# A change to a kernel

A Trainium2 kernel in Tile. Each change is traced through the code before it is run; then its result is given, and at the end why.

## The inputs

From the reference program:

~~~python
D_MODEL = 1024
BATCH = 1
SEQ = 1024
DEPTH = 1
CHUNK = 64
N_META = 16
ATTN_HEADS = 8
ATTN_HEAD_DIM = 64
ATTN_WIDTH = ATTN_HEADS * ATTN_HEAD_DIM
Q_BLOCK = 128
SSM_WIDTH = 512
SSM_GROUP = 16
SSM_GROUPS = SSM_WIDTH // SSM_GROUP
SSM_STATE = 64
D_FF = 2816
CONV_WIDTH = 3
RMS_EPS = 1e-6
SPLITS = (ATTN_WIDTH, 2 * ATTN_WIDTH, 3 * ATTN_WIDTH, 3 * ATTN_WIDTH + ATTN_HEADS,
          3 * ATTN_WIDTH + ATTN_HEADS + SSM_WIDTH)
IN_WIDTH = 3 * ATTN_WIDTH + ATTN_HEADS + SSM_WIDTH + 2 * D_MODEL
kernel_name = "hybrid_fox_s5_convffn_meta"
_drawn_inputs = setup_inputs
def setup_inputs(seed: int = 0) -> dict:
    key = jax.random.key(seed)
    ks = jax.random.split(key, 24)
    f32 = jnp.float32
    n = lambda k, shape, s: jax.random.normal(k, shape, f32) * s
    L = DEPTH
    log_dt = jax.random.uniform(ks[13], (L, SSM_GROUPS), f32, math.log(1e-3), math.log(1e-1))
    lam_im = jnp.broadcast_to(math.pi * jnp.arange(SSM_STATE, dtype=f32), (L, SSM_GROUPS, SSM_STATE))
    return {
        "x": jax.random.normal(ks[0], (BATCH, SEQ, D_MODEL), f32),
        "meta_tokens": n(ks[1], (N_META, D_MODEL), 1.0),
        "norm_mix_g": 1.0 + n(ks[2], (L, D_MODEL), 0.02),
        "w_in": n(ks[3], (L, D_MODEL, IN_WIDTH), D_MODEL ** -0.5),
        "b_forget": 2.0 + n(ks[4], (L, ATTN_HEADS), 0.5),
        "w_attn_out": n(ks[5], (L, ATTN_WIDTH, D_MODEL), ATTN_WIDTH ** -0.5),
        "ssm_lambda_re": -0.5 + n(ks[6], (L, SSM_GROUPS, SSM_STATE), 0.01),
        "ssm_lambda_im": lam_im + n(ks[7], (L, SSM_GROUPS, SSM_STATE), 0.01),
        "ssm_b_re": n(ks[8], (L, SSM_GROUPS, SSM_STATE, SSM_GROUP), (2 * SSM_GROUP) ** -0.5),
        "ssm_b_im": n(ks[9], (L, SSM_GROUPS, SSM_STATE, SSM_GROUP), (2 * SSM_GROUP) ** -0.5),
        "ssm_c_re": n(ks[10], (L, SSM_GROUPS, SSM_GROUP, SSM_STATE), SSM_STATE ** -0.5),
        "ssm_c_im": n(ks[11], (L, SSM_GROUPS, SSM_GROUP, SSM_STATE), SSM_STATE ** -0.5),
        "ssm_d": n(ks[12], (L, SSM_WIDTH), 1.0),
        "ssm_log_dt": log_dt,
        "w_glu": n(ks[14], (L, SSM_WIDTH, 2 * D_MODEL), SSM_WIDTH ** -0.5),
        "w_o": n(ks[15], (L, D_MODEL, D_MODEL), D_MODEL ** -0.5),
        "norm_ffn_g": 1.0 + n(ks[16], (L, D_MODEL), 0.02),
        "w_ffn_up": n(ks[17], (L, D_MODEL, 2 * D_FF), D_MODEL ** -0.5),
        "ffn_conv_w": n(ks[18], (L, CONV_WIDTH, 2 * D_FF), CONV_WIDTH ** -0.5),
        "ffn_conv_b": n(ks[19], (L, 2 * D_FF), 0.01),
        "w_ffn_down": n(ks[20], (L, D_FF, D_MODEL), D_FF ** -0.5),
        "norm_final_g": 1.0 + n(ks[21], (D_MODEL,), 0.02),
    }
def setup_inputs(seed=0):
    import zlib
    import numpy as np
    out = dict(_drawn_inputs(seed))
    spreads = {}
    factors = {'norm_mix_g': 6.29,
     'ssm_lambda_re': 8.0,
     'ssm_lambda_im': 2.953,
     'ssm_b_re': 4.144,
     'ssm_b_im': 4.179,
     'ssm_c_re': 4.199,
     'ssm_c_im': 4.172,
     'ssm_log_dt': 3.037,
     'norm_ffn_g': 4.012,
     'ffn_conv_b': 8.0,
     'norm_final_g': 2.747}
    for name, (base, spread) in spreads.items():
        noise = np.random.default_rng([zlib.crc32(name.encode()), seed]).standard_normal(out[name].shape)
        drawn = base * np.exp(spread * noise) if base else spread * noise
        out[name] = __import__('jax').numpy.asarray(drawn.astype(out[name].dtype))
    for name, factor in factors.items():
        out[name] = (out[name] * factor).astype(out[name].dtype)
    return out
~~~

## The kernel

This version passes the check below. Parts that the changes do not touch are left out, as marked.

~~~python
import math
from contextlib import ExitStack
import concourse.bass as bass
import concourse.tile as tile
from concourse import mybir
from concourse.masks import make_identity
from concourse._compat import with_exitstack
F = mybir.dt.float32
R = mybir.dt.float32r
I32 = mybir.dt.int32
BF = mybir.dt.bfloat16
AF = mybir.ActivationFunctionType
ALU = mybir.AluOpType
AX = mybir.AxisListType
PSUM = bass.MemoryType.PSUM
DRAM = bass.MemoryType.DRAM
P = 128
D = 1024
KD = D // P
META = 16
SEQ = 1024
L = META + SEQ
H = 8
DH = 64
AW = H * DH
SW = 512
G = 32
GC = 16
NS = 64
DFF = 2816
NFF = DFF // P
EPS = 1e-6
T0 = META - 2
LQ = L - T0
CH = 8
NCH = L // CH
GQ = G // 4
BLK = [(0, 272), (272, 384), (656, 384)]
QBLK = [(0, 342), (342, 342), (684, 342)]
TILES = [(0, META)] + [(META + P * i, P) for i in range(SEQ // P)]
@with_exitstack
def block_kernel(ctx, tc, x, meta, g1, w_q, w_k, w_v, w_f, w_u, w_g, b_f, w_ao, lam_d, bw_d, cw_d,
# ... lines 43 to 46 left out
    V, S, GP, PE, SY = nc.vector, nc.scalar, nc.gpsimd, nc.tensor, nc.sync
    def pool(stack, name, bufs=1, side=None, **k):
        return stack.enter_context(
            tc.tile_pool(name=name, bufs=bufs, side=side, reuse_waits="tile", **k))
# ... lines 51 to 56 left out
    def mm_ps():
        mm_n[0] += 1
        if mm_n[1] and mm_n[0] % 4 == 0:
            return po_ps()
        return pp.tile([P, 512], F, tag="mm", name="mm", bufs=3)
    def po_ps():
        return pp.tile([P, 512], F, tag="po", name="po", bufs=1)
    def s_ps(name="sp"):
        return pp.tile([P, 512], F, tag="sp", name=name, bufs=2)
    alt = [0]
    def st_ps():
        alt[0] ^= 1
        return s_ps() if alt[0] else t_ps()
    def t_ps(name="tp"):
        return pp.tile([P, 512], F, tag="tp", name=name, bufs=2)
    ident = cp.tile([P, P], F, name="ident")
    make_identity(nc, ident)
    nhalf = cp.tile([P, 1], F, name="nhalf")
    V.memset(nhalf, -0.5)
    one = cp.tile([P, 1], F, name="one")
    V.memset(one, 1.0)
    u_d = dp.tile([SW // P, P, P // GC, NCH], F, name="u_d")
    y_d = dp.tile([SW // P, P, P // GC, NCH], F, name="y_d")
    g_d = dp.tile([2 * D, LQ], F, name="g_d")
    m_d = dp.tile([D, LQ], F, name="m_d")
    f_d = dp.tile([H, L], F, name="f_d")
    l_d = dp.tile([H, L], F, name="l_d")
    o_d = dp.tile([AW, L], F, name="o_d")
    h_d = dp.tile([SEQ, D], F, name="h_d")
    a_d = dp.tile([DFF, SEQ], F, name="a_d")
    t_d = {p: dp.tile([DFF // 2, 512], F, name=f"t_d{p}") for p in (1, 2, 3, 5)}
    def stack(pl, t, n, s_=None):
        if s_ is None:
            s_ = pl.tile([P, KD, 64], R, tag="stk", name="stk")
        GP.memset(s_.bitcast(F), 0.0)
        for o, src in ((0, xhi), (32, xlo)):
            GP.tensor_copy(s_[:, :, o:o + n], src[:, :, t:t + n].bitcast(F))
        return s_
    def stacked(ps, s_, whi, wlo):
        for i in range(KD):
            PE.matmul(ps[:64], s_[:, i], whi[:, i], start=(i == 0), stop=False)
            PE.matmul(ps[:64], s_[:, i], wlo[:, i], start=False, stop=(i == KD - 1))
    def after(inst, first):
        tc.add_manual_dep(inst.ins, first.ins.name, mybir.DependencyInfo(
            mybir.DependencyClass.NoSync, mybir.DependencyReason.DATA), reason="order")
    def split_lo(eng, out_, src, hi):
        return eng.tensor_tensor(out_, src, hi.bitcast(F), ALU.subtract)
    def wchunk(src, k, eng=None, act=False, adds=False):
        raw = wp.tile([P, k, P], F, tag="raw", name="raw", padded_shape=[P, KD, P])
        (GP if act else SY).dma_start(raw, src)
        hi = wp.tile([P, k, P], R, tag="whi", name="whi", padded_shape=[P, KD, P])
        lo = wp.tile([P, k, P], R, tag="wlo", name="wlo", padded_shape=[P, KD, P])
# ... lines 109 to 118 left out
    def dense_steps(ps, whi, wlo, ahi, alo, k):
        for i in range(k):
            yield PE.matmul(ps, whi[:, i, :], ahi[:, i], start=(i == 0), stop=False)
            yield PE.matmul(ps, whi[:, i, :], alo[:, i], start=False, stop=False)
            yield PE.matmul(ps, wlo[:, i, :], ahi[:, i], start=False, stop=(i == k - 1))
    def dense(*a):
        run(dense_steps(*a))
    def run(gen):
        for _ in gen:
            pass
    def norm_rows(pl, src, n, gB, xs, sq=None):
        if sq is None:
            sq = pl.tile([P, D], BF, tag="sq", name="sq")
        ss = pl.tile([P, 1], F, tag="ss", name="ss", bufs=3)
        sq_ = S.activation(sq[:n], src, AF.Square, accum_out=ss[:n])
        va = pl.tile([P, 1], F, tag="vr", name="vr", bufs=3)
        V.tensor_scalar(va[:n], ss[:n], 1.0 / D, EPS, ALU.mult, ALU.add)
        rs = pl.tile([P, 1], F, tag="rs", name="rs", bufs=3)
        GP.tensor_tensor(rs[:n], va[:n], nhalf[:n], ALU.pow)
        scaled = V.scalar_tensor_tensor(out=xs[:n], in0=src, scalar=rs[:n], in1=gB[:n], op0=ALU.mult, op1=ALU.mult)
        return sq_, scaled
# ... lines 140 to 152 left out
    def m_ps():
        return pp.tile([P, 512], F, tag="mm", name="mm", bufs=3)
    def parts(B, pieces, shift):
        return [(n, p0, shift + p0, [[t_[:, :, p0:p0 + n] for t_ in b] for b in B]) for p0, n in pieces]
    def seven(pl, A, kh, pieces, top, bot, one_by_one=False):
# ... lines 158 to 161 left out
        for n, l_, r_, B in pieces:
            if isinstance(pl, list):
                c1, u2, u3 = (t_[:, :n] for t_ in pl[len(st)])
            else:
                c1, u2, u3 = (pl.tile([P, wide], F, tag=tag, name=tag, bufs=2)[:, :n] for tag in ("c1", "u2", "u3"))
            st.append(dict(n=n, c1=c1, u2=u2, u3=u3, l=slice(l_, l_ + n), r=slice(r_, r_ + n), B=B))
        def prod(q, key, bank, a, b):
            joins = bank is None
            if not joins:
                q[key] = bank()[:, :q["n"]]
            ps, b = q[key], q["B"][b]
            for i in range(kh):
                bh, bl = (t_[:, i] for t_ in b)
                PE.matmul(ps, a[0][:, i], bh, start=(i == 0 and not joins), stop=False, skip_group_check=True)
                PE.matmul(ps, a[0][:, i], bl, start=False, stop=False, skip_group_check=True)
                PE.matmul(ps, a[1][:, i], bh, start=False, stop=(i == kh - 1), skip_group_check=True)
            return ps
        def add(to, a, b):
            V.tensor_tensor(to, a, b, ALU.add)
# ... lines 181 to 189 left out
    def weight_forms(a11, a12, a21, a22, combine, split_q):
        A11 = split_q(a11)
        s3 = combine(a11, a21, ALU.subtract)
        s2 = combine(a22, s3, ALU.subtract)
        S2, A12, S3 = split_q(s2), split_q(a12), split_q(s3)
        s4 = combine(a12, s2, ALU.subtract)
        s1 = combine(a21, a22, ALU.add)
        S1, A22, S4 = split_q(s1), split_q(a22), split_q(s4)
        return [A11, S3, S2, S1, A12, A22, S4]
    turn = [0]
    def rot():
        turn[0] += 1
        return (t_ps, s_ps, t_ps, s_ps, po_ps)[turn[0] % 5]()
    xp = pool(ctx, "feat", side="left")
    xhi = xp.tile([P, KD, L], R, name="xhi")
    xlo = xp.tile([P, KD, L], R, name="xlo")
# ... lines 206 to 209 left out
    g1B = sp.tile([P, D], F, tag="pc1", name="g1B")
    uc = {}
    uraw = [wp.tile([P, KD, P], F, tag="raw", name="uraw") for _ in range(2)]
    uraw += [sp.tile([P, KD, P], F, tag="Tm", name="uraw", bufs=2) for _ in range(2)]
    for tag, shape, n in (("U", [P, D], 2), ("ta", [P, GQ // 2, NCH], 1), ("tb", [P, GQ // 2, NCH], 1),
                          ("sm", [P, G], 1), ("usb", [P, CH, NCH], 2), *((t_, [P, CH, NCH], 1) for t_ in
                          ("pc0", "psn0", "pc1", "psn1")), ("sy", [P, D], 3), ("Gm", [P, D], 2)):
        sp.tile(shape, F, tag=tag, name=tag, bufs=n)
    def u_weights(m):
        hi = wp.tile([P, KD, P], R, tag="whi", name="whi")
        lo = wp.tile([P, KD, P], R, tag="wlo", name="wlo")
        for j in range(2):
            sl = slice(4 * j, 4 * j + 4)
            S.copy(hi[:, sl], uraw[m][:, sl])
            split_lo(V, lo[:, sl], uraw[m][:, sl], hi[:, sl])
        uc[m] = hi, lo
    xm = sp.tile([META, D], F, tag="tq", name="xm", bufs=3)
# ... lines 227 to 229 left out
    xts = [sp.tile([P, D], F, tag=tag, name="xt", bufs=n) for tag, n in (("sy", 3), ("Gm", 2), ("Wi", 2), ("U", 2))
# ... lines 231 to 241 left out
    sq1 = sp.tile([P, D], BF, tag="psn1", name="sq")
# ... lines 243 to 260 left out
    def u_proj(m0):
        us = {}
        for m in (m0, m0 + 1):
            if m not in uc:
                u_weights(m)
            us[m] = sp.tile([P, CH, NCH], F, tag="usb", name="usb", bufs=2)
        order = [(b, m) for b in BLK for m in (m0, m0 + 1)]
# ... lines 268 to 276 left out
    def begin(q):
        ssm_tables(q)
        chains[q] = ssm_chain(q)
        next(chains[q])
# ... lines 281 to 290 left out
    okeep = {}
    def gate_chunk(i, pl, tanh):
        whi, wlo = wchunk(w_g[i], KD, GP, act=not tanh, adds=not tanh)
        if tanh:
            gs = pl.tile([P, LQ], F, tag="gs", name="gs", bufs=1)
        for t, n in QBLK:
# ... lines 297 to 301 left out
            else:
                gs = pl.tile([P, LQ // 3], F, tag="gs", name="gs", bufs=2)
# ... lines 304 to 317 left out
    fraw = fp.tile([P, KD, H], F, name="fraw")
    wf = fp.tile([P, KD, 64], R, name="wf")
    bf = fp.tile([H, 1], F, name="bf")
    def forget_w():
        SY.dma_start(fraw, w_f)
        SY.dma_start(bf, b_f.unsqueeze(1))
        GP.memset(wf.bitcast(F), 0.0)
        S.copy(wf[:, :, :H], fraw)
        split_lo(V, wf[:, :, 32:32 + H], fraw, wf[:, :, :H])
    st_k = ExitStack()
    qps = [pool(st_k, "qkA", side="left")]
    def qk_tiles(pr):
        return {n: qps[pr % 2].tile([P, L], R, tag=n, name=n) for n in ("q0", "q1", "k0", "k1", "kl")}
    def project_qk(pr, t_):
        for w in range(2):
            whi, wlo = wchunk((w_q, w_k)[w][pr], KD, GP if pr else V, act=pr == 0)
# ... lines 334 to 353 left out
    TH = L // 2
    NC2 = NCH // 2
    T3, T2, T1 = ([zp.tile([P, 2, TH], R, name=f"z{i}{w}") for w in "hl"] for i in (3, 2, 1))
    zhi = zp.tile([P, 4, L], R, name="zhi")
    zlo = zp.tile([P, 4, L], R, name="zlo")
    def zblock(r, h_):
        return [t_[:, 2 * r:2 * r + 2, TH * h_:TH * h_ + TH] for t_ in (zhi, zlo)]
    def forget():
        fl_ = gz.tile([P, L], F, tag="gl", name="fl_", bufs=2)[:H]
        fx = gz.tile([P, L], F, tag="gl", name="fx", bufs=2)[:H]
        for t, n in BLK:
            ps = mm_ps()
            for i in range(KD):
                PE.matmul(ps[:64, :n], wf[:, i, :], xhi[:, i, t:t + n], start=(i == 0), stop=False)
                PE.matmul(ps[:64, :n], wf[:, i, :], xlo[:, i, t:t + n], start=False, stop=(i == KD - 1))
            S.copy(fx[:, t:t + n], ps[32:32 + H, :n])
            V.scalar_tensor_tensor(out=fl_[:, t:t + n], in0=ps[:H, :n], scalar=bf, in1=fx[:, t:t + n],
                                   op0=ALU.add, op1=ALU.add)
        SY.dma_start(l_d, fl_)
    def forget_sums():
        fl_ = gz.tile([P, L], F, tag="ms", name="fl_", bufs=2)[:H]
        fx = gz.tile([P, L], F, tag="ms", name="fx", bufs=2)[:H]
        SY.dma_start(fl_, l_d)
        V.scalar_tensor_tensor(out=fx, in0=fl_, scalar=-1.0, in1=fl_, op0=ALU.mult, op1=ALU.max)
        S.activation(fx, fx, AF.Exp, scale=-1.0)
        S.activation(fx, fx, AF.Ln, bias=one[:H])
        V.scalar_tensor_tensor(out=fx, in0=fl_, scalar=0.0, in1=fx, op0=ALU.min, op1=ALU.subtract)
# ... lines 381 to 385 left out
    def fold(t_):
        return t_.rearrange("p (n j) -> p j n", j=CH)
    def load_z():
        zts = []
        for m in range(4):
            tag = "gl" if m % 2 else "ms"
            zt = gz.tile([P, CH, NCH], F, tag=tag, name="zt", bufs=2)
# ... lines 393 to 396 left out
        for m in range(4):
# ... lines 398 to 400 left out
            split_lo(V, zl, zts[m][:, :, :w_], zh)
        def part(r, h_, k):
            return zts[2 * r + k][:, :, NC2 * h_:NC2 * h_ + NC2]
        T4 = zblock(0, 1)
        for k in range(2):
            fa, fb = (gz.tile([P, L], F, tag="cg", name="zf", bufs=2) for _ in range(2))
# ... lines 407 to 417 left out
    def glu(i):
        gs = gz.tile([P, LQ], F, tag="gl", name="gl", bufs=2, padded_shape=[P, L])
        SY.dma_start(gs, g_d[D + P * i:D + P * i + P])
        raw = wp.tile([P, KD, P], F, tag="raw", name="raw")
        for q in range(2):
            SY.dma_start(raw[:, 4 * q:4 * q + 4], w_glu[KD * q + i])
        def split_q(src):
            t_ = slots[n_used[0] % len(slots)]
            n_used[0] += 1
            S.copy(t_[:, 0], src)
            split_lo(GP if i and n_used[0] % 7 in (5, 6) else V, t_[:, 1], src, t_[:, 0])
            return t_[:, 0], t_[:, 1]
        def combine(a, b, op):
            f_ = zp.tile([P, 2, P], F, tag="sf", name="sf", bufs=2)
            (GP if i else V).tensor_tensor(f_, a, b, op)
            return f_
        A = weight_forms(raw[:, 0:2], raw[:, 2:4], raw[:, 4:6], raw[:, 6:8], combine, split_q)
        ms = gz.tile([P, L], F, tag="ms", name="ms", bufs=2)
        cg = gz.tile([P, L], F, tag="cg", name="cg", bufs=2)
# ... lines 437 to 439 left out
    def gate(i, gs, ms, cg, behind=None):
        for q in range(3):
            sl = slice(342 * q, 342 * q + 342)
            sg = S.activation(cg[:, sl], cg[:, sl], AF.Sigmoid)
            if behind is not None:
                after(sg, behind)
            GP.tensor_tensor(cg[:, sl], cg[:, sl], gs[:, sl], ALU.mult)
            V.tensor_tensor(ms[:, sl], ms[:, sl], cg[:, sl], ALU.mult)
        SY.dma_start(m_d[P * i:P * i + P], ms)
# ... lines 449 to 451 left out
    qk = qk_tiles(0)
# ... lines 453 to 456 left out
    for q in range(4):
        t_ = wp.tile([P, 2, 2, 2, P], R, tag="wlo" if q % 2 else "whi", name="ops")
        slots += [t_[:, 0], t_[:, 1]]
    t_ = zp.tile([P, 2, 2, 2, P], R, name="ops")
# ... lines 461 to 467 left out
    vt = vp.tile([P, len(TILES), H, P], R, name="vt")
# ... lines 469 to 471 left out
    wvh = wvp.tile([P, KD, AW], R, name="wvh")
    wvl = wvp.tile([P, KD, AW], R, name="wvl")
    def value_weights(q):
        if q < 2:
            raw = wp.tile([P, 2, AW], F, tag="raw", name="raw")
        else:
            raw = gz.tile([P, L], F, tag="gl" if q == 2 else "cg", name="raw", bufs=2)
            raw = raw[:, :2 * AW].rearrange("p (k m) -> p k m", k=2)
        SY.dma_start(raw, w_v[:, 2 * q:2 * q + 2])
        sl = slice(2 * q, 2 * q + 2)
        cp_ = S.copy(wvh[:, sl], raw)
        split_lo(V, wvl[:, sl], raw, wvh[:, sl])
        return cp_
    def values():
        def lead(ps, t, n):
            for i in range(KD):
                PE.matmul(ps[:n], xhi[:, i, t:t + n], wvh[:, i], start=(i == 0), stop=False)
                PE.matmul(ps[:n], xlo[:, i, t:t + n], wvh[:, i], start=False, stop=False)
            return ps
        ahead = {c: lead(mm_ps(), *TILES[c]) for c in (1, 2)}
        for c, (t, n) in [*enumerate(TILES)][1:] + [(0, TILES[0])]:
            ps = ahead.get(c) or mm_ps()
            o = ps[:n]
            if c == 0:
                stacked(ps, vstk, wvh, wvl)
                mv = wvp.tile([META, AW], F, name="mv")
# ... lines 498 to 500 left out
            else:
                if c not in ahead:
                    lead(ps, t, n)
                for i in range(KD):
                    PE.matmul(o, xhi[:, i, t:t + n], wvl[:, i], start=False, stop=(i == KD - 1))
            p3 = o.rearrange("p (h d) -> p h d", d=DH)
            S.copy(vt[:n, c, :, :DH], p3)
            split_lo(V, vt[:n, c, :, DH:], p3, vt[:n, c, :, :DH])
    firsts = [value_weights(q) for q in range(4)]
    gate(*last_glu, behind=firsts[3])
    vstk = stack(wvp, 0, META)
    forget_sums()
    values()
# ... lines 514 to 517 left out
    st_a = ExitStack()
    qps.append(pool(st_k, "qkB", side="left"))
    ap = pool(st_a, "attn", side="left")
    KS = [META + P * c for c in range(len(TILES))]
    qzero = [[ap.tile([P, P], R, name=f"qz{e}{j}") for j in range(2)] for e in range(2)]
# ... lines 523 to 525 left out
    def scores(t_, e, c, fb):
        t, n = TILES[c]
        kc = KS[c]
        Qs, Ks = t_[f"q{e}"], t_[f"k{e}"]
        hr = slice(64 * e, 64 * e + 64)
        m_ = max(n, 32)
        dg = kc - n
        qz = qzero[e][c % 2]
        GP.tensor_copy(qz[hr, :m_], Qs[hr, t:t + m_].bitcast(F))
        fm = ap.tile([P, P], F, tag="fm", name="fm", bufs=2)
        GP.affine_select(out=fm[:n, :n], in_=fb[:n, dg:kc], pattern=[[-1, n]],
                         compare_op=ALU.is_ge, fill=-1e30, base=0, channel_multiplier=1)
        pt = ap.tile([P, L], F, tag="pt", name="pt", bufs=4)
        mx = ap.tile([P, 4], F, tag="mx", name="mx", bufs=4)
        nb = -(-kc // 512)
        w = -(-kc // nb // 8) * 8
        ns = 0
        for b in range(nb):
            a0, a1 = b * w, min(kc, b * w + w)
            ps = s_ps()
            PE.matmul(ps[:m_, :a1 - a0], Qs[:, t:t + m_], Ks[:, a0:a1], start=True, stop=False)
            PE.matmul(ps[:m_, :a1 - a0], qz[:, :m_], t_["kl"][:, a0:a1], start=False, stop=True)
            for lo, hi, src in ((a0, min(a1, dg), fb), (max(a0, dg), a1, None)):
                if hi <= lo:
                    continue
                s_ = fb[:n, lo:hi] if src is not None else fm[:n, lo - dg:hi - dg]
                V.tensor_tensor_reduce(out=pt[:n, lo:hi], in0=ps[:n, lo - a0:hi - a0], in1=s_, scale=1.0,
                                       scalar=-3e38, op0=ALU.add, op1=ALU.max, accum_out=mx[:n, ns:ns + 1])
                ns += 1
        nm = ap.tile([P, 4], F, tag="nm", name="nm", bufs=4)
        if ns > 1:
            V.reduce_max(nm[:n, 0:1], mx[:n, :ns], axis=AX.X)
        V.tensor_scalar(nm[:n, 1:2], nm[:n, 0:1] if ns > 1 else mx[:n, :1], -0.125, None, ALU.mult)
        S.activation(pt[:n, :kc], pt[:n, :kc], AF.Exp, bias=nm[:n, 1:2], scale=0.125, accum_out=nm[:n, 2:3])
        V.reciprocal(nm[:n, 3:4], nm[:n, 2:3])
        GP.tensor_scalar(pt[:n, :kc], pt[:n, :kc], nm[:n, 3:4], 1.0, ALU.mult, ALU.mult)
        return pt
    def pv(h, cs, pts, ob):
        e = h % 2
        t, n = TILES[cs[0]]
        w = n * len(cs)
        po = po_ps()
        groups = [(0,)] + [(j, j + 1) for j in range(1, cs[-1], 2)]
        def order(grp):
            return grp[::-1] if grp[-1] > cs[0] else grp
        def keys(grp):
            return P if cs[0] else TILES[grp[0]][1]
        def turn(grp):
            tp = t_ps()
            kn = keys(grp)
            z = 0
            for gi, kk in enumerate(order(grp)):
                for ci, p_ in enumerate(pts):
                    k0 = TILES[kk][0]
                    o = (gi * len(pts) + ci) * n
                    if kk > cs[ci]:
                        z = o + n
                        continue
                    PE.transpose(tp[:kn, o:o + n], p_[:n, k0:k0 + kn], ident[:n, :n])
            tw = len(grp) * w
            th = ap.tile([P, 512], R, tag="th", name="th", bufs=2)
            tl = ap.tile([P, 512], R, tag="tl", name="tl", bufs=2)
            if z:
                GP.memset(th[:kn, :z].bitcast(F), 0.0)
                GP.memset(tl[:kn, :z].bitcast(F), 0.0)
            S.copy(th[:kn, z:tw], tp[:kn, z:tw])
            split_lo(V, tl[:kn, z:tw], tp[:kn, z:tw], th[:kn, z:tw])
            return th, tl
        nxt = turn(groups[0])
        for g_, grp in enumerate(groups):
            th, tl = nxt
            kn = keys(grp)
            if g_ + 1 < len(groups):
                nxt = turn(groups[g_ + 1])
            if n == P:
                fill()
            for gi, kk in enumerate(order(grp)):
                last = kk == order(groups[-1])[-1]
                PE.matmul(po[:, :w], vt[:kn, kk, h, :], th[:kn, gi * w:gi * w + w], start=(kk == 0), stop=False)
                mk = PE.matmul(po[:, :w], vt[:kn, kk, h, :], tl[:kn, gi * w:gi * w + w], start=False, stop=last)
            marks.append(mk)
        ot = ap.tile([64, 256], F, tag="ot", name="ot", bufs=1)
        S.copy(ot[:, :w], po[64:, :w])
        V.tensor_tensor(ob[64 * e:64 * e + 64, :w], po[:64, :w], ot[:, :w], ALU.add)
    GA = [2, 1, 1, 3]
    SLACK = 5
    QKN = 2 * len(BLK) * 3 * KD
    GAN = len(QBLK) * 3 * KD
    HOOKS = 2 * sum(1 + (c + 1) // 2 for c in range(1, len(TILES), 2))
    stream = iter(())
    left = [0, 0]
    marks = []
    def fill():
        k = -(-left[0] // max(1, left[1]))
        left[1] -= 1
        anchor = marks[-SLACK] if len(marks) >= SLACK else None
        for _ in range(k):
            if left[0] > 0:
                left[0] -= 1
                mm = next(stream, None)
                if mm is not None and anchor is not None:
                    tc.add_manual_dep(mm.ins, anchor.ins.name, mybir.DependencyInfo(
                        mybir.DependencyClass.NoSync, mybir.DependencyReason.DATA), reason="spread")
                    anchor = None
    def chain_(*gens):
        for g_ in gens:
            yield from g_
    units = [((0,), e) for e in range(2)] + [((c, c + 1), e) for c in range(1, len(TILES), 2) for e in range(2)]
    mm_n[1] = False
    done = 0
    for pr in range(H // 2):
        fbs = []
        for e in range(2):
            fb = ap.tile([P, L], F, tag="fb", name="fb", bufs=2)
            SY.dma_start(fb, f_d[2 * pr + e].partition_broadcast(P))
            fbs.append(fb)
        gens, cnt = [], 0
        last_pair = pr == H // 2 - 1
        if not last_pair:
            qk_next = qk_tiles(pr + 1)
            gens.append(project_qk(pr + 1, qk_next))
            cnt += QKN
        for i in range(done, done + GA[pr]):
            gens.append(gate_chunk(i, ap, True))
            cnt += GAN
        done += GA[pr]
        stream = chain_(*gens)
        left[:] = [cnt, HOOKS]
        if pr == 0:
            for _ in range(24):
                next(stream)
                left[0] -= 1
        obs = {}
        def second(cs, e, pts):
            if e == 0:
                obs[cs] = ap.tile([P, 256], F, tag="ob", name="ob", bufs=1)
            pv(2 * pr + e, cs, pts, obs[cs])
            if e == 1:
                t, w = TILES[cs[0]][0], sum(TILES[c][1] for c in cs)
                if last_pair:
                    oh, ol = okeep[pr]
                    S.copy(oh[:, t:t + w], obs[cs][:, :w])
                    split_lo(V, ol[:, t:t + w], obs[cs][:, :w], oh[:, t:t + w])
                else:
                    SY.dma_start(o_d[P * pr:P * pr + P, t:t + w], obs[cs][:, :w])
        if last_pair:
            spare = qk_tiles(pr + 1)
            okeep[pr] = (spare["q0"], spare["q1"])
            okeep[0] = (spare["k0"], spare["k1"])
            of = spare["kl"].bitcast(F)
            SY.dma_start(of, o_d[:P])
            S.copy(spare["k0"], of)
            split_lo(GP, spare["k1"], of, spare["k0"])
        prev = None
        for cs, e in units:
            pts = [scores(qk, e, c, fbs[e]) for c in cs]
            if prev:
                second(*prev)
            prev = (cs, e, pts)
        second(*prev)
        run(stream)
        if pr < H // 2 - 1:
            qk = qk_next
    st_a.close()
    st_v.close()
    if "o_d" in dbg:
        SY.dma_start(dbg["o_d"], o_d)
    mm_n[1] = True
    st_o = ExitStack()
    wop = pool(st_o, "wo", side="right")
    def wo_half(pl, hf, rp, rtag):
        hi = pl.tile([P, KD, 512], R, name=f"woh{hf}")
        lo = pl.tile([P, KD, 512], R, name=f"wol{hf}")
        for m in range(4):
            raw = rp.tile([P, KD, P], F, tag=rtag, name="raw", bufs=1 if rtag == "wraw" else 2)
            SY.dma_start(raw, w_o[4 * hf + m])
            sl = slice(P * m, P * m + P)
            S.copy(hi[:, :, sl], raw)
            split_lo(V, lo[:, :, sl], raw, hi[:, :, sl])
        return hi, lo
    st_m = ExitStack()
    mg = pool(st_m, "mergein", side="left")
    for m in (1, 2):
        of = mg.tile([P, LQ], F, tag="mi", name="of", bufs=2)
        S.dma_start(of, o_d[P * m:P * m + P, T0:])
        okeep[m] = mg.tile([P, LQ], R, name=f"ohi{m}"), mg.tile([P, LQ], R, name=f"olo{m}")
        S.copy(okeep[m][0], of)
        split_lo(V, okeep[m][1], of, okeep[m][0])
    def side_loads(i):
        ga = None
        if i < KD - 1:
            ga = mg.tile([P, LQ], F, tag="ga", name="ga", bufs=2)
            SY.dma_start(ga, g_d[P * i:P * i + P])
        mi = mg.tile([P, LQ], F, tag="mi", name="mi", bufs=2)
        SY.dma_start(mi, m_d[P * i:P * i + P])
        return ga, mi
    side = side_loads(0)
    for mm in gate_chunk(KD - 1, mg, True):
        tc.add_manual_dep(mm.ins, marks[-1].ins.name, mybir.DependencyInfo(
            mybir.DependencyClass.NoSync, mybir.DependencyReason.DATA), reason="reserve")
    os_ = [(m, *(o[:, -LQ:] for o in okeep[m])) for m in (0, 3, 1, 2)]
    for i in range(KD):
        ga, mi = side if i == 0 else side_loads(i)
        ga = ga if i < KD - 1 else okeep["g"]
        whi, wlo = wchunk(w_ao[i], 4)
        for t, n in QBLK:
            ps = mm_ps()
            for m, oh, ol in os_:
                PE.matmul(ps[:, :n], whi[:, m, :], oh[:, t:t + n], start=(m == 0), stop=False)
                PE.matmul(ps[:, :n], whi[:, m, :], ol[:, t:t + n], start=False, stop=False)
                PE.matmul(ps[:, :n], wlo[:, m, :], oh[:, t:t + n], start=False, stop=(m == 2))
            V.tensor_tensor(ga[:, t:t + n], ps[:, :n], ga[:, t:t + n], ALU.mult)
        V.tensor_tensor(mi, mi, ga, ALU.add)
        S.copy(xhi[:, i, T0:], mi)
        split_lo(GP, xlo[:, i, T0:], mi, xhi[:, i, T0:])
        if i == 1:
            wo = [wo_half(wop, 0, mg, "wraw")]
# ... lines 743 to 746 left out
    QP = 256
    KH = KD // 2
    st_t = ExitStack()
    tl = pool(st_t, "tleft", side="left")
    SLOT = KH * (QP + 2)
    def slot(tag, n, name, dt=F):
        return tl.tile([P, n], dt, tag=tag, name=name, padded_shape=[P, SLOT])
# ... lines 754 to 761 left out
    g2B = n2.tile([P, D], F, name="g2B")
# ... lines 763 to 766 left out
    def wo_tile(hf, c, t, n):
# ... lines 768 to 771 left out
        if c == 0:
            stacked(ps, hstk, woh, wol)
            ml = n2.tile([2, 512], F, tag="xs", name="ml", bufs=2, padded_shape=[2, D])
# ... lines 775 to 790 left out
    cwt = fc.tile([P, 4, 2 * NFF], F, name="cwt")
    SY.dma_start(cwt, cwt_d)
    def cwc(j, m):
        return cwt[:, j, m:m + 1]
    rp = pool(st_r, "upw", side="right")
    for q in range(3):
        rp.tile([P, KD, P], F, tag="raw", name="raw", bufs=3)
    for q in range(8):
        rp.tile([P, 2, KH, P], R, tag="sw", name="sw", bufs=8)
    st_f = ExitStack()
    fp = pool(st_f, "upf", side="right")
    for q in range(2):
        fp.tile([P, KH, P], F, tag="sf", name="sf", bufs=2)
    t1 = pool(st_f, "tright", side="right")
    PW = [QP, QP + 2]
    PL = [(0, QP), (2 * QP, 3 * QP)]
    HOME = {(0, 1): "a1", (0, 2): "a2", (0, 3): "hm", (0, 4): "stk", (1, 3): "h0", (1, 4): "h1", (1, 1): "h2", (1, 2): "h3"}
    raws = {}
    def place(tag, p, name, dt):
        pl = t1 if tag in ("a1", "a2") else tl
        t_ = pl.tile([P, KH * PW[p]], dt, tag=tag, name=name, padded_shape=[P, SLOT])
        return t_.rearrange("p (k n) -> p k n", k=KH)
    def form(p, q):
        if (p, q) not in raws:
            raws[p, q] = place(HOME[p, q], p, f"t{q}f", F)
        return raws[p, q]
    def keep(hf, t3, col, n):
        a = col - T0
        for p in range(2):
            for h_ in range(2):
                q0 = PL[p][h_]
                lo_, hi_ = max(a, q0), min(a + n, q0 + PW[p])
                if lo_ < hi_:
                    S.copy(form(p, (1 if h_ else 3) + hf)[:, :, lo_ - q0:hi_ - q0], t3[:, :, lo_ - a:hi_ - a])
    copied = []
    for c, (t, n) in N2:
        dst = wo_tile(1, c, t, n)
        xs = n2.tile([P, D], F, tag="xs", name="xs", bufs=2)
# ... lines 829 to 838 left out
    for q in range(3):
        ha.tile([P, LQ], F, tag="h", name="hg", bufs=3, padded_shape=[P, LQ + 2])
    def up_raw(m):
        raw = rp.tile([P, KD, P], F, tag="raw", name="raw", bufs=3)
        SY.dma_start(raw, w_up[m])
        return raw
    def ring():
        t_ = rp.tile([P, 2, KH, P], R, tag="sw", name="sw", bufs=8)
        return t_[:, 0], t_[:, 1]
    def split_q(src):
        hi, lo = ring()
        S.copy(hi, src)
        split_lo(V, lo, src, hi)
        return hi, lo
    sums = []
    def combine(a, b, op):
        f_ = fp.tile([P, KH, P], F, tag="sf", name="sf", bufs=2)
        sums.append(GP.tensor_tensor(f_, a, b, op))
        return f_
    def w_block(k, h_, j):
        c0 = P * (2 * j + k)
        return w_dn[c0:c0 + P, 512 * h_:512 * h_ + 512]
    def down_weight_sums(i, first):
        def own(p, j):
            return t_d[p][P * j:P * j + P]
        for back, p, src, more in ((0, 3, lambda j: w_block(0, 0, j), False), (0, 1, lambda j: w_block(0, 1, j), False),
                                   (1, 3, lambda j: w_block(0, 1, j), True), (1, 1, lambda j: w_block(1, 1, j), True),
                                   (2, 2, lambda j: own(3, j), False), (3, 2, lambda j: w_block(1, 1, j), True),
                                   (4, 5, lambda j: own(2, j), False), (5, 5, lambda j: w_block(1, 0, j), True)):
            j = i - back
            if 0 <= j < NFF // 2:
                d_ = GP.dma_start(own(p, j), src(j), accum_op=ALU.add) if more else SY.dma_start(own(p, j), src(j))
                after(d_, first)
    def glue(g_, v_, c):
        S.activation(g_, g_, AF.Silu)
        (V if c == NFF - 1 else GP).tensor_tensor(v_, v_, g_, ALU.mult)
        (GP if c >= NFF - 2 else SY).dma_start(a_d[P * c:P * c + P], v_)
    convs = []
    def conv_out(m, tag):
        return slot("h4" if tag == "og" else "h5", SEQ, tag)
    def plain_pair(c):
        res = []
        last = c == NFF - 1
        banks = iter((m_ps, m_ps, m_ps, s_ps, t_ps, s_ps) if last else (m_ps, m_ps, m_ps, po_ps, m_ps, m_ps))
        for m, tag in ((NFF + c, "og"), (c, "ov")):
            raw = up_raw(m)
            w2 = [split_q(raw[:, KH * q:KH * q + KH]) for q in range(2)]
            if last:
                o = down1.tile([P, SEQ], F, tag=tag, name=tag, padded_shape=[P, LQ + 2])
# ... lines 888 to 907 left out
    LOW = {2: ("hm", "stk"), 3: ("a1", "a2"), 1: ("h6", "h7"), 4: ("h3", "h2")}
    def token_forms(p):
        b, d, a, c = (form(p, q) for q in (1, 2, 3, 4))
        T3, T1, T2, T4 = d, b, a, c
        def op(o, u, v, how):
            for k in range(0, KH, 2):
                V.tensor_tensor(*(t_[:, k:k + 2] for t_ in (o, u, v)), how)
# ... lines 915 to 919 left out
        for i, t_ in ((2, T2), (3, T3), (1, T1), (4, T4)):
            if p == 0:
                hi, lo = (tq.tile([P, KH, QP], R, name=f"t{i}{w}") for w in "hl")
# ... lines 923 to 936 left out
        def x_(r, h_):
            c0 = T0 + PL[p][h_]
            return [t_[:, KH * r:KH * r + KH, c0:c0 + PW[p]] for t_ in (xhi, xlo)]
        return PW[p], *PL[p], [x_(0, 0), done[3], done[2], done[1], x_(1, 0), done[4], x_(1, 1)]
    def block_pair(c):
        rg, rv = up_raw(NFF + c), up_raw(c)
        n_ = len(sums)
        A = weight_forms(rg[:, :KH], rg[:, KH:], rv[:, :KH], rv[:, KH:], combine, split_q)
        down_weight_sums(c - 2, sums[n_])
        hg = ha.tile([P, LQ], F, tag="h", name="hg", bufs=3, padded_shape=[P, LQ + 2])
        hv = ha.tile([P, LQ], F, tag="h", name="hv", bufs=3, padded_shape=[P, LQ + 2])
# ... lines 948 to 969 left out
    def op_tiles(a, b):
        return [down1.tile([P, 4, 512], R, name=f"op{q}") for q in range(a, b)]
    def a_room(kh):
        for q in range(3):
            down1.tile([P, 512], F, tag=f"a{kh}{q}", name="ar")
# ... lines 975 to 977 left out
    for tag in ("og", "ov"):
        down1.tile([P, D], F, tag=tag, name=tag, padded_shape=[P, LQ + 2])
    for q in range(8):
        down1.tile([P, 512], F, tag="w", name="wr", bufs=8)
# ... lines 982 to 985 left out
    def flat(t_):
        return t_.rearrange("p k n -> p (k n)")
# ... lines 988 to 991 left out
    def raw_tile(j, k, h_):
        if (k, h_) not in pairs.setdefault(j, {}):
            if j % 4 < 3:
                t_ = down1.tile([P, 512], F, tag=f"a{k}{h_}{j % 4}", name="ar")
            else:
                if k == 0:
                    halves[j, h_] = (dn.tile([P, D], F, tag="a3", name="a3") if h_ else
                                     down1.tile([P, D], F, tag="og", name="a3", padded_shape=[P, LQ + 2]))
# ... lines 1000 to 1006 left out
    USES = {0: ((0, 0),), 4: ((1, 0),), 1: ((0, 0), (0, 1)), 2: ((1, 1), (0, 0)), 5: ((1, 1),), 3: ((1, 1), (0, 1)),
            6: ((0, 0), (1, 0))}
    def forms(g, p):
# ... lines 1010 to 1015 left out
        for j in groups[g]:
            wr.append(down1.tile([P, 512], F, tag="w", name="wr", bufs=8))
            SY.dma_start(wr[-1], w_block(*own_w[p], j) if p in own_w else t_d[p][P * j:P * j + P])
        sub, add = ALU.subtract, ALU.add
# ... lines 1020 to 1047 left out
    JOINS = {4: 0, 5: 1, 6: 3}
    MINUS = (1, 2, 3, 6)
    SETS = ((m_ps, m_ps, m_ps, po_ps), (s_ps, t_ps, s_ps, t_ps))
    held = {}
    def banks(g, p):
        if p in JOINS:
            return held[JOINS[p]]
        held[p] = [b() for b in SETS[(g + (p == 1)) % 2]]
        if (g, p) == items[-2]:
            spare.append(s_ps())
        return held[p]
    spare = []
    HALF = [slice(0, 512), slice(512, D)]
    ss = {}
    def square(c, cols):
        s_ = dn.tile([P, 1], F, tag="ss", name="ss", bufs=4)
        S.activation(sq[:, :cols.stop - cols.start], hs[c][:, cols], AF.Square, accum_out=s_)
        va = dn.tile([P, 1], F, tag="va", name="va", bufs=12)
        ss[c], more = va, ss.get(c, eps)
        return S.activation(va, s_, AF.Identity, bias=more, scale=1.0 / D)
    def finish(c, a, b):
        rs = dn.tile([P, 1], F, tag="rs", name="rs", bufs=2)
        GP.tensor_tensor(rs, ss[c], nhalf, ALU.pow)
        right = V.scalar_tensor_tensor(out=hs[c][:, b], in0=hs[c][:, b], scalar=rs, in1=gfB[:, b], op0=ALU.mult, op1=ALU.mult)
        SY.dma_start(out[P * c:P * c + P, b], hs[c][:, b])
        left = S.activation(hs[c][:, a], hs[c][:, a], AF.Copy, scale=rs)
        S.dma_start(out[P * c:P * c + P, a], hs[c][:, a])
        scaled.append((right, left))
    scaled = []
    def product(g, p, slots, first, last, cuts):
        l_, r_ = HALF
        joins = p in JOINS
# ... lines 1080 to 1122 left out
    ORDER = (0, 4, 1, 2, 5, 3, 6)
    groups = [range(0, 3), range(3, 7), range(7, 11)]
# ... lines 1125 to 1127 left out
    def prepare():
        new = []
        while len(ready) < len(items) and room[0] >= len(groups[items[len(ready)][0]]):
            g, p = items[len(ready)]
            room[0] -= len(groups[g])
            ready[g, p], mine = forms(g, p)
            new += mine
        return new
# ... lines 1136 to 1139 left out
    sq = dn.tile([P, 512], BF, name="sq")
    eps = dn.tile([P, 1], F, name="eps")
    V.memset(eps, EPS)
    for tag, b_ in (("ss", 4), ("va", 12), ("rs", 2)):
        for q in range(b_):
            dn.tile([P, 1], F, tag=tag, name=tag, bufs=b_)
    gfB = down1.tile([P, D], F, tag="ov", name="gfB", padded_shape=[P, LQ + 2])
    dn.tile([P, D], F, tag="a3", name="a3")
    hs = {c: dn.tile([P, D], F, name=f"hs{c}") for c in range(KD)}
    u2 = [dn.tile([P, 512], F, name=f"u2{c}") for c in range(4)]
# ... lines 1150 to 1158 left out
def ssm(tc, after, sp, s_ps, ident, u_d, y_d, lam_d, bw_d, cw_d, d_sk, l_dt):
    nc = tc.nc
    V, S, GP, PE, SY = nc.vector, nc.scalar, nc.gpsimd, nc.tensor, nc.sync
    n_small = [0]
    log = []
    def TS(*a):
        log.append(V.tensor_scalar(*a))
    def TT(*a):
        log.append(V.tensor_tensor(*a))
    bufs = dict(Gm=2, Tm=2, Wi=2, U=2, tq=3, sy=3, wr=2, wi=2, dt8=1, ta=1, tb=1, pc0=1, psn0=1, pc1=1, psn1=1, dg=1)
    def big(tag, shape, name=None):
        return sp.tile(shape, F, tag=tag, name=name or tag, bufs=bufs[tag])
    def sm(shape, name=None, dt=F):
        n_small[0] += 1
        nm = name or f"sm{n_small[0]}"
        return sp.tile(shape, dt, name=nm, tag=nm)
# ... lines 1175 to 1181 left out
    def loads():
        SY.dma_start(cAB, cw_d)
        SY.dma_start(bw, bw_d)
        SY.dma_start(dT, d_sk)
    def rest():
# ... lines 1187 to 1193 left out
        W = [P, G]
        def rnd(o, a):
            TS(o, a, 12582912.0, 12582912.0, ALU.add, ALU.subtract)
        def STT(o, a, c, b, op0, op1):
            log.append(V.scalar_tensor_tensor(out=o, in0=a, scalar=c, in1=b, op0=op0, op1=op1))
        def horner(o, z, cs):
            TS(o, z, cs[0], None, ALU.mult)
            for c in cs[1:]:
                STT(o, o, c, z, ALU.add, ALU.mult)
        def expf(o, a):
            n, r, t, e = tmp
            TS(n, a, 1.4426950408889634, None, ALU.mult)
            TS(n, n, -126.0, 127.0, ALU.max, ALU.min)
            rnd(n, n)
            STT(r, n, -0.693359375, a, ALU.mult, ALU.add)
            STT(r, n, 2.12194440e-4, r, ALU.mult, ALU.add)
            horner(t, r, [1 / 5040, 1 / 720, 1 / 120, 1 / 24, 1 / 6, 0.5, 1.0])
            TS(e, n, 127.0, 8388608.0, ALU.add, ALU.mult)
            STT(o, t, 1.0, e.bitcast(F), ALU.add, ALU.mult)
        def absf(o, a):
            V.scalar_tensor_tensor(out=o, in0=a, scalar=-1.0, in1=a, op0=ALU.mult, op1=ALU.max)
        def cmul(o, a, br, bi, t, u):
            TT(t, a, br, ALU.mult)
            TT(u, a, bi, ALU.mult)
            TT(o[:, 0], t[:, 0], u[:, 1], ALU.subtract)
            TT(o[:, 1], t[:, 1], u[:, 0], ALU.add)
# ... lines 1220 to 1222 left out
        a, th = sm(W), sm(W)
# ... lines 1224 to 1230 left out
        V.scalar_tensor_tensor(out=r, in0=k, scalar=-1.5703125, in1=th, op0=ALU.mult, op1=ALU.add)
        V.scalar_tensor_tensor(out=r, in0=k, scalar=-4.837512969970703125e-4, in1=r, op0=ALU.mult, op1=ALU.add)
        V.scalar_tensor_tensor(out=r, in0=k, scalar=-7.54978995489188216e-8, in1=r, op0=ALU.mult, op1=ALU.add)
# ... lines 1234 to 1236 left out
        cs, sn = ec[:, 0], ec[:, 1]
# ... lines 1238 to 1244 left out
        V.scalar_tensor_tensor(out=m, in0=t1, scalar=-4.0, in1=k, op0=ALU.mult, op1=ALU.add)
# ... lines 1246 to 1252 left out
        E = big("wr", [P, 2, CH, G], "E")
        w1, w2 = (big(n, [P, 2, 4, G], n) for n in ("ta", "tb"))
        def both(t_, n):
            return t_.unsqueeze(1).broadcast_to([P, 2, n, G])
# ... lines 1257 to 1263 left out
        pr, pi = sm([P, CH + 1, G]), sm([P, CH + 1, G])
# ... lines 1265 to 1289 left out
        NP_ = G // 2
        NLG = NCH.bit_length()
# ... lines 1292 to 1303 left out
        NH = NP_ // 2
# ... lines 1305 to 1334 left out
        SH = [P, G, GC]
        def bc(t_):
            return t_.unsqueeze(2).broadcast_to(SH)
# ... lines 1338 to 1343 left out
        HQ = GQ // 2
# ... lines 1345 to 1352 left out
            def bcx(t_, n):
                return t_[:, g0:g0 + GQ].unsqueeze(2).broadcast_to([P, GQ, n, GC])
            def bcp(t_, n):
                return t_[:, :n, g0:g0 + GQ].rearrange("p t g -> p g t").unsqueeze(3).broadcast_to([P, GQ, n, GC])
# ... lines 1357 to 1389 left out
        def chain(qt):
            g0 = qt * GQ
            Gm, Tm, Wi, dt8 = state.pop(qt)
            U = big("U", [P, GQ, NCH])
# ... lines 1394 to 1413 left out
            def fl(t_):
                return t_.rearrange("p a n -> p (a n)")
# ... lines 1416 to 1431 left out
            Y = big("sy", [P, GQ, NCH], "Y")
# ... lines 1433 to 1445 left out
_OUTS = [((1, SEQ, D), "float32")]
# ... lines 1447 to 1450 left out
    def by_rows(w):
        return w.reshape(-1, P, w.shape[1]).transpose(1, 0, 2)
    def blocks(w):
        return w.reshape(w.shape[0] // P, P, -1, P).transpose(2, 1, 0, 3)
    def twice(re, im):
        return _np.stack([_np.concatenate([re, im]), _np.concatenate([im, re])], axis=1)
# ... lines 1457 to 1468 left out
def kernel(**inputs):
# ... lines 1470 to 1476 left out
    for name, a in _laid_out(**inputs).items():
        a = _np.ascontiguousarray(a)
        arrays[f"in_{name}_dram"] = a
        args.append(nc.dram_tensor(f"in_{name}_dram", a.shape, _mybir.dt.from_np(a.dtype), kind="ExternalInput").ap())
    for i, (shape, dtype) in enumerate(_OUTS):
        dt = _mybir.dt.from_np(_np.dtype(dtype))
        args.append(nc.dram_tensor(f"out_{i}_dram", shape, dt, kind="ExternalOutput").ap())
# ... lines 1484 to 1488 left out
~~~

## The check

Each version is built for the chip and then run in the instruction-level simulator with its race detector on. The run must end, and the outputs must be finite and agree with the reference within bounds. A version can fail by a data race, a semaphore race, a deadlock, NaN or inf, wrong values, a read of memory that it has not written, or a refusal by the build. The simulator fills memory that was never written with NaN and refuses most reads of bytes that still belong to an earlier tile. Tile gives a tile its slot at its first write; tiles of one tag take their slots in the order in which the code first writes them, while other ready work may be reordered; a deadlock over slots is found when the kernel is built.

## Change 1, to the kernel above

~~~diff
--- before.py
+++ after.py
@@ -535,8 +535,12 @@
         fm = ap.tile([P, P], F, tag="fm", name="fm", bufs=2)
         GP.affine_select(out=fm[:n, :n], in_=fb[:n, dg:kc], pattern=[[-1, n]],
                          compare_op=ALU.is_ge, fill=-1e30, base=0, channel_multiplier=1)
-        pt = ap.tile([P, L], F, tag="pt", name="pt", bufs=4)
-        mx = ap.tile([P, 4], F, tag="mx", name="mx", bufs=4)
+        if c:
+            pt = ap.tile([P, L], F, tag="pt", name="pt", bufs=4)
+        else:
+            pt = ap.tile([P, P], F, tag="p0", name="p0", bufs=2)
+            GP.memset(pt, 0.0)
+        mx = ap.tile([P, 4], F, tag="mx", name="mx", bufs=3)
         nb = -(-kc // 512)
         w = -(-kc // nb // 8) * 8
         ns = 0
@@ -560,58 +564,64 @@
         V.reciprocal(nm[:n, 3:4], nm[:n, 2:3])
         GP.tensor_scalar(pt[:n, :kc], pt[:n, :kc], nm[:n, 3:4], 1.0, ALU.mult, ALU.mult)
         return pt
-    def pv(h, cs, pts, ob):
+    def pv(h, cs, pts, ob, first):
         e = h % 2
-        t, n = TILES[cs[0]]
+        n = TILES[cs[0]][1]
         w = n * len(cs)
+        extra = META - T0 if first is not None else 0
         po = po_ps()
         groups = [(0,)] + [(j, j + 1) for j in range(1, cs[-1], 2)]
         def order(grp):
             return grp[::-1] if grp[-1] > cs[0] else grp
-        def keys(grp):
-            return P if cs[0] else TILES[grp[0]][1]
+        def width(grp):
+            return w + extra * (grp == (0,))
         def turn(grp):
             tp = t_ps()
-            kn = keys(grp)
             z = 0
+            if width(grp) > w:
+                PE.transpose(tp[:, :P], first, ident)
+                tp = tp[:, T0:]
             for gi, kk in enumerate(order(grp)):
                 for ci, p_ in enumerate(pts):
                     k0 = TILES[kk][0]
-                    o = (gi * len(pts) + ci) * n
+                    o = (gi * len(pts) + ci) * n + width(grp) - w
                     if kk > cs[ci]:
                         z = o + n
                         continue
-                    PE.transpose(tp[:kn, o:o + n], p_[:n, k0:k0 + kn], ident[:n, :n])
+                    PE.transpose(tp[:, o:o + n], p_[:n, k0:k0 + P], ident[:n, :n])
             tw = len(grp) * w
+            if width(grp) > w:
+                tw += extra
             th = ap.tile([P, 512], R, tag="th", name="th", bufs=2)
             tl = ap.tile([P, 512], R, tag="tl", name="tl", bufs=2)
             if z:
-                GP.memset(th[:kn, :z].bitcast(F), 0.0)
-                GP.memset(tl[:kn, :z].bitcast(F), 0.0)
-            S.copy(th[:kn, z:tw], tp[:kn, z:tw])
-            split_lo(V, tl[:kn, z:tw], tp[:kn, z:tw], th[:kn, z:tw])
+                GP.memset(th[:, :z].bitcast(F), 0.0)
+                GP.memset(tl[:, :z].bitcast(F), 0.0)
+            S.copy(th[:, z:tw], tp[:, z:tw])
+            split_lo(V, tl[:, z:tw], tp[:, z:tw], th[:, z:tw])
             return th, tl
         nxt = turn(groups[0])
         for g_, grp in enumerate(groups):
             th, tl = nxt
-            kn = keys(grp)
             if g_ + 1 < len(groups):
                 nxt = turn(groups[g_ + 1])
-            if n == P:
-                fill()
-            for gi, kk in enumerate(order(grp)):
-                last = kk == order(groups[-1])[-1]
-                PE.matmul(po[:, :w], vt[:kn, kk, h, :], th[:kn, gi * w:gi * w + w], start=(kk == 0), stop=False)
-                mk = PE.matmul(po[:, :w], vt[:kn, kk, h, :], tl[:kn, gi * w:gi * w + w], start=False, stop=last)
+            fill()
+            for part in (th, tl):
+                for gi, kk in enumerate(order(grp)):
+                    o = slice(gi * w, gi * w + width(grp))
+                    mk = PE.matmul(po[:, w + extra - width(grp):w + extra], vt[:, kk, h, :], part[:, o], start=(kk == 0 and part is th),
+                                   stop=(part is tl and kk == order(groups[-1])[-1]))
             marks.append(mk)
-        ot = ap.tile([64, 256], F, tag="ot", name="ot", bufs=1)
-        S.copy(ot[:, :w], po[64:, :w])
-        V.tensor_tensor(ob[64 * e:64 * e + 64, :w], po[:64, :w], ot[:, :w], ALU.add)
+        w += extra
+        oh = ob[64 * e:64 * e + 64, :w]
+        S.copy(oh, po[64:, :w])
+        V.tensor_tensor(oh, po[:64, :w], oh, ALU.add)
     GA = [2, 1, 1, 3]
     SLACK = 5
     QKN = 2 * len(BLK) * 3 * KD
     GAN = len(QBLK) * 3 * KD
     HOOKS = 2 * sum(1 + (c + 1) // 2 for c in range(1, len(TILES), 2))
+    LAST_UNIT = 1 + (len(TILES) - 1) // 2
     stream = iter(())
     left = [0, 0]
     marks = []
@@ -630,9 +640,27 @@
     def chain_(*gens):
         for g_ in gens:
             yield from g_
-    units = [((0,), e) for e in range(2)] + [((c, c + 1), e) for c in range(1, len(TILES), 2) for e in range(2)]
+    units = [((c, c + 1), e) for c in range(1, len(TILES), 2) for e in range(2)]
     mm_n[1] = False
     done = 0
+    obs = {}
+    prev = None
+    def second(pr, cs, e, pts, first):
+        last_pair = pr == H // 2 - 1
+        if e == 0:
+            obs[cs] = ap.tile([P, 256 + META - T0], F, tag="ob", name="ob", bufs=1)
+        pv(2 * pr + e, cs, pts, obs[cs], first)
+        if e == 1:
+            t, w = TILES[cs[0]][0], sum(TILES[c][1] for c in cs)
+            if first is not None:
+                t, w = T0, w + META - T0
+            ob = obs[cs][:, :w]
+            if last_pair:
+                oh, ol = okeep[pr]
+                S.copy(oh[:, t:t + w], ob)
+                split_lo(V, ol[:, t:t + w], ob, oh[:, t:t + w])
+            else:
+                SY.dma_start(o_d[P * pr:P * pr + P, t:t + w], ob)
     for pr in range(H // 2):
         fbs = []
         for e in range(2):
@@ -650,39 +678,27 @@
             cnt += GAN
         done += GA[pr]
         stream = chain_(*gens)
-        left[:] = [cnt, HOOKS]
+        left[:] = [cnt, HOOKS - LAST_UNIT * (pr == 0) + LAST_UNIT * last_pair]
         if pr == 0:
             for _ in range(24):
                 next(stream)
                 left[0] -= 1
-        obs = {}
-        def second(cs, e, pts):
-            if e == 0:
-                obs[cs] = ap.tile([P, 256], F, tag="ob", name="ob", bufs=1)
-            pv(2 * pr + e, cs, pts, obs[cs])
-            if e == 1:
-                t, w = TILES[cs[0]][0], sum(TILES[c][1] for c in cs)
-                if last_pair:
-                    oh, ol = okeep[pr]
-                    S.copy(oh[:, t:t + w], obs[cs][:, :w])
-                    split_lo(V, ol[:, t:t + w], obs[cs][:, :w], oh[:, t:t + w])
-                else:
-                    SY.dma_start(o_d[P * pr:P * pr + P, t:t + w], obs[cs][:, :w])
         if last_pair:
             spare = qk_tiles(pr + 1)
             okeep[pr] = (spare["q0"], spare["q1"])
             okeep[0] = (spare["k0"], spare["k1"])
             of = spare["kl"].bitcast(F)
-            SY.dma_start(of, o_d[:P])
-            S.copy(spare["k0"], of)
-            split_lo(GP, spare["k1"], of, spare["k0"])
-        prev = None
+            SY.dma_start(of[:, T0:], o_d[:P, T0:])
+            S.copy(spare["k0"][:, T0:], of[:, T0:])
+            split_lo(GP, spare["k1"][:, T0:], of[:, T0:], spare["k0"][:, T0:])
         for cs, e in units:
             pts = [scores(qk, e, c, fbs[e]) for c in cs]
+            first = scores(qk, e, 0, fbs[e]) if cs == units[0][0] else None
             if prev:
                 second(*prev)
-            prev = (cs, e, pts)
-        second(*prev)
+            prev = (pr, cs, e, pts, first)
+        if last_pair:
+            second(*prev)
         run(stream)
         if pr < H // 2 - 1:
             qk = qk_next
~~~

### Trace

1. The diff, hunk by hunk.
 - `scores`: chunk 0 takes a new tile, tag `p0`, [128,128] F, bufs 2, with `GP.memset(pt, 0.0)`. Other chunks keep `pt`. `mx` goes from 4 bufs to 3.
 - `pv`: new argument `first`, with `extra` = 16−14 = 2 when it is given. `keys` goes and `width` comes. Group (0,) gets a leading 128×128 transpose into `tp` and a view `tp[:, T0:]`. The matmuls run all `th`, then all `tl`. `ot` goes, and ScalarE now writes into `ob`.
 - `LAST_UNIT`; the `(0,)` units go; `second` moves out and takes `pr` and `first`; `ob` grows to 258 columns.
 - The hook count changes, `prev` survives from pair to pair, and the `o_d[:P]` reload is cut to columns T0 onward.

2. Space in the attention pool, per partition. `ot` leaves: 256·4 = 1024 B. `p0` enters: 2·128·4 = 1024 B. `ob` goes from 1024 to 1032 B, which is 1056 at 32-byte granularity. `mx` loses one 16-byte buffer, 32 padded. Net growth is 0 padded and −8 unpadded, so space does not move.

3. Is every byte of `p0` written before the full transpose reads it? For c=0: t=0, n=16, kc=16, m_=32, dg=0, nb=1, w=16. The first inner range is (0, min(16,0)), which is skipped; the second is (0,16), using `fm[:16, 0:16]`. `tensor_tensor_reduce` writes `pt[:16,0:16]`, and Exp and the GpSimd scale work on the same square. The memset covers all the rest with zeros. It precedes these writes in the code on the same tile, so Tile orders GpSimd before VectorE. No NaN reaches the PE.

4. Columns in `tp` for cs=(1,2), group (0,), w=256. `PE.transpose(tp[:, :P], first, ident)` fills columns 0–127, where columns 14 and 15 hold queries 14 and 15. After the shift by 14, the pts go to o = 0+2 = 2 and 130, that is physical 16–143 and 144–271. They overwrite columns 16–127 of the first transpose, later on the same in-order engine. tw = 256+2 = 258, so the copy reads physical 14–271: two meta queries, then 256 ordinary ones. The top is 272 of 512, inside the bank.

5. Reads of `p_`: chunk 1 has kc=144, and group (0,) reads 0:128, which is written. Group (1,2) is ordered (2,1). For kk=2, ci=0 is skipped with z=128 and ci=1 goes to 128–255; kk=1 fills 256–511. The memset covers 0–127 and the copy 128–511. For cs=(7,8) the last group gives the same figures, and chunk 8 is read at 912:1040 of kc=1040. Full.

6. Does `vt[:, 0, h, :]` read unwritten rows 16–127? The old line used `kn = P` whenever `cs[0]` was nonzero, so those same rows were already read with nonzero probabilities for keys 16–127. A correct old result needs them to be zero. The line that zeroes them is left out; the printed old use fixes their content. For the two meta queries the weights there are zero as well.

7. `po`: group (0,) has width 258 and writes `po[:, 0:258]`; later groups write `po[:, 2:258]`. `start` is true only for kk=0 with `th`, which is the first matmul and the widest. Its `tl` partner adds onto 0:258. Every later matmul lies inside bits already set. Columns 0–1 hold only the keys of chunk 0, which is the whole causal row for queries 14 and 15. The values are right.

8. The matmul carrying `stop` covers 2:258, so it does not write columns 0–1. Is that a fault? The Trainium skill's PSUM page says `last_mm` acts like flag 0x0 and that a synchronised read in mid-group is allowed, so the data are sound. Elsewhere the code passes `skip_group_check=True` where a group reopens after its stop, so the builder or simulator has some check. Whether that check works per bank or per column is not shown, and a refusal cannot be derived from the printed lines. This stays a residual risk.

9. `S.copy(oh, po[64:, :w])`, then `V.tensor_tensor(oh, po[:64, :w], oh, ALU.add)`. For e=1 the inputs start at PSUM partition 0 and SBUF partition 64. The VectorE page's hang clause and the compiler's start-partition refusal concern two SBUF inputs; here one is PSUM. Only one input is from PSUM, as required. Output equals in1 element for element, and the RAW from ScalarE is tracked on `ob`. This is legal by the stated rules.

10. Slots, now that `prev` crosses pairs. `pt`: entering a pair, two are held by `prev` and two are new, so 4; unit k−2 was released by the `second` called in iteration k−1. `p0`: the e=0 and e=1 tiles make 2, both consumed before the next pair. `th`/`tl`/`tp`: the current and next group, 2 each. `po` and `ob`: one each, and the earlier reader is always emitted before the next writer. `mx` is read out inside `scores`. Program order therefore always has a free slot.

11. Does the deferred unit read anything that the next pair overwrites? `pv` reads `pts`, `vt`, `ident` and `ob`, none of them `qk` or `fb`. The stream of pair pr+1 projects pr+2 into pair pr's tiles, after all scores of pr were emitted. `spare` in pair 3 uses `qps[0]`, last read by scores of pair 2. `obs` sits outside the loop, so e=1 of (7,8) finds its tile.

12. Hooks: `fill` runs once per group: 2,3,4,5 for the four chunk pairs, so HOOKS = 28 and LAST_UNIT = 5. Pair 0 gives 23, pairs 1 and 2 give 5+23 = 28, pair 3 gives 33. These match `left`. `run(stream)` drains the rest anyway.

13. Output coverage: (1,2) writes t=14, w=258, that is 14–271; then 272–527 and onward to 1039. Columns 0–13 are no longer written. Readers: `of[:, T0:]` from `o_d[:P, T0:]`, the m=1,2 loads with `T0:`, and `o[:, -LQ:]`, which starts at 1040−1026 = 14. Nobody printed reads 0–13 except the `dbg` copy, which is conditional. `second` takes its own `pr`, so pair 2's late unit goes to DRAM rows 256–383, and pair 3's to `okeep[3]`, which is set before the loop.

14. Weighing: indices, slots, space and coverage all close. The riskiest new access is the read of `po` columns 0–1, started at 0:258 while the matmul with `stop` writes only 2:258; the first matmul with `start` covers them and the sum is complete. Next is the mixed-base add into `ob`, which has only one SBUF input. The forecast is a pass, with some doubt left for a group check.

Verdict before the run: it passes the check (chance of passing: 73 in 100).

### Result

The version passed the check. It also gave the right result on a Trainium2 chip.

## Why change 1 passed

A near version produced NaN or inf:

~~~text
NonfiniteError: o_d_81 has 1792 nan elements, 1.3461538461538463%
~~~

From that version to this one:

~~~diff
--- before.py
+++ after.py
@@ -689,7 +689,7 @@
             okeep[0] = (spare["k0"], spare["k1"])
             of = spare["kl"].bitcast(F)
-            SY.dma_start(of, o_d[:P])
-            S.copy(spare["k0"], of)
-            split_lo(GP, spare["k1"], of, spare["k0"])
+            SY.dma_start(of[:, T0:], o_d[:P, T0:])
+            S.copy(spare["k0"][:, T0:], of[:, T0:])
+            split_lo(GP, spare["k1"][:, T0:], of[:, T0:], spare["k0"][:, T0:])
         for cs, e in units:
             pts = [scores(qk, e, c, fbs[e]) for c in cs]
~~~

The change removes the `(0,)` units. The first store of each pair now starts at `t, w = T0, w + META - T0`, that is column 14 with 258 columns, so columns 0–13 of `o_d` are never written. Any reader of those columns meets memory the kernel did not fill.

The line that keeps this right is `SY.dma_start(of[:, T0:], o_d[:P, T0:])`, with the matching `T0:` slices on `S.copy` and `split_lo`. The copies leave columns 0–13 of `spare["k0"]` and `spare["k1"]` unwritten too, but `os_` takes only `o[:, -LQ:]`, which starts at 1040 − 1026 = 14.

The near version kept `SY.dma_start(of, o_d[:P])`. Its message counts 1792 NaN elements in `o_d_81`: 128 rows × 14 columns. The percentage fits too: 1792 of 128 × 1040 = 133120 is 1.346 %. So the message points to exactly the unwritten block of that read. In the kernel before the change the full-width load was safe because the `(0,)` units stored columns 0–15 of the rows of pair 0, which that load reads.

The deciding rule, that the simulator fills never-written memory with NaN, comes from the statement of the check; that a read of it in `o_d_81` then stops the run comes from the message; the column ranges come from the code. The result states that the passing version was also right on a chip. The near version on a chip: not run.

The trace in hindsight. The forecast was right. Step 13 decided it: it found that "Columns 0–13 are no longer written" and matched every printed reader but the conditional `dbg` copy to a start at column 14, which is where the near version failed. Recounted: 28 hooks split 23, 28, 28, 33; `tp` columns 14–271; four `pt` and two `p0` tiles live.

Step 6 rested on left-out lines for the zero rows of `vt`, though the old `kn = P` use supports it. Step 8 left open whether a `stop` over columns 2–257 would be refused for a group begun over 0–257; the run shows that it is not. The last step ranked that and the `ob` add above the `o_d` columns, yet step 13 had closed the latter.

To carry over. When a change narrows the columns stored to a DRAM scratch tensor, list every later load of that tensor and check that each starts no earlier than the first column still written, including whole-row loads such as `o_d[:P]`.
